# Start-up phase: sharing the weight-split work between the Pool and Vector engines, and finer waits in the first projected chunk

A Trainium2 kernel in raw Bass, reviewed for correctness before it was run.

## The reference

~~~python
import jax, jax.numpy as jnp
from jax import lax
import numpy as np
D_MODEL = 1024
BATCH = 1
SEQ = 1024
DEPTH = 1
DEC_BATCH = 8
DEC_SEQ = 8
PAST_LEN = 1024
PAGE_SIZE = 128
D_MIX = D_MODEL
HEAD_DIM = 64
H_GLA = (3 * D_MIX) // (8 * HEAD_DIM)
GLA_DK = HEAD_DIM // 2
GLA_DV = HEAD_DIM
GLA_LR = 16
GLA_GATE_NORM = 16.0
GLA_CHUNK = 64
GLA_W = H_GLA * GLA_DV
POOL_WIDTH = D_MIX // 4
POOL_WINDOWS = (2, 4, 8, 16)
POOL_GROUP = POOL_WIDTH // 4
POOL_HIST = 16 - 1
H_FOX = (3 * D_MIX) // (8 * HEAD_DIM)
FOX_W = H_FOX * HEAD_DIM
Q_BLOCK = 128
N_META = 16
EPS = 1e-6
SPLIT_SIZES = (H_GLA * GLA_DK, H_GLA * GLA_DK, GLA_W, GLA_LR, GLA_W,
               POOL_WIDTH, POOL_WIDTH,
               FOX_W, FOX_W, FOX_W, H_FOX, FOX_W)
D_IN = sum(SPLIT_SIZES)
SPLIT_IDX = tuple(sum(SPLIT_SIZES[:i + 1]) for i in range(len(SPLIT_SIZES) - 1))
kernel_name = "hymba_gla_pool_fox_step"
def rmsnorm(x, g):
    xf = x.astype(jnp.float32)
    y = xf * lax.rsqrt(jnp.mean(xf * xf, axis=-1, keepdims=True) + EPS)
    return (y * g.astype(jnp.float32)).astype(x.dtype)
def mixer_inputs(h, pre, wi, w_up, b_gate, bf):
    B, T, _ = h.shape
    (gq, gk, gv, glr, gg, pv, pg, fq, fk, fv, ff, fg) = jnp.split(rmsnorm(h, pre) @ wi, SPLIT_IDX, axis=-1)
    f32 = jnp.float32
    q = gq.reshape(B, T, H_GLA, GLA_DK).astype(f32) * (GLA_DK ** -0.5)
    k = gk.reshape(B, T, H_GLA, GLA_DK).astype(f32)
    v = gv.reshape(B, T, H_GLA, GLA_DV).astype(f32)
    g = (jax.nn.log_sigmoid((glr @ w_up + b_gate).astype(f32)) / GLA_GATE_NORM).reshape(B, T, H_GLA, GLA_DK)
    fq = fq.reshape(B, T, H_FOX, HEAD_DIM)
    fk = fk.reshape(B, T, H_FOX, HEAD_DIM)
    fv = fv.reshape(B, T, H_FOX, HEAD_DIM)
    logf = jax.nn.log_sigmoid((ff + bf).astype(f32))
    return q, k, v, g, gg, pv, pg, fq, fk, fv, logf, fg
def gla_chunked(q, k, v, g, s0):
    B, T, H, _ = q.shape
    dv = v.shape[-1]
    c = GLA_CHUNK if T % GLA_CHUNK == 0 else T
    n = T // c
    def chunks(a):
        return a.reshape(B, n, c, H, a.shape[-1]).transpose(1, 0, 3, 2, 4)
    causal = jnp.tril(jnp.ones((c, c), dtype=bool))
    def step(s, inp):
        qc, kc, vc, gc = inp
        b = jnp.cumsum(gc, axis=2)
        qe = qc * jnp.exp(b)
        ke = kc * jnp.exp(-b)
        a = jnp.where(causal, jnp.einsum('bhtk,bhsk->bhts', qe, ke), 0.0)
        o = jnp.einsum('bhts,bhsv->bhtv', a, vc) + jnp.einsum('bhtk,bhkv->bhtv', qe, s)
        b_end = b[:, :, -1:, :]
        s_new = (jnp.exp(b_end[:, :, 0, :])[..., None] * s
                 + jnp.einsum('bhsk,bhsv->bhkv', kc * jnp.exp(b_end - b), vc))
        return s_new, o
    s, o = lax.scan(step, s0.astype(jnp.float32), (chunks(q), chunks(k), chunks(v), chunks(g)))
    return o.transpose(1, 0, 3, 2, 4).reshape(B, T, H, dv), s
def pool_mix(v, hist, pos0, pw, ps):
    B, T, C = v.shape
    P = POOL_HIST
    ext = jnp.concatenate([hist.astype(jnp.float32), v.astype(jnp.float32)], axis=1)
    c = jnp.concatenate([jnp.zeros((B, 1, C), jnp.float32), jnp.cumsum(ext, axis=1)], axis=1)
    end = c[:, P + 1:P + 1 + T]
    pos = pos0 + jnp.arange(T)
    means = []
    for gi, w in enumerate(POOL_WINDOWS):
        sl = slice(gi * POOL_GROUP, (gi + 1) * POOL_GROUP)
        cnt = jnp.minimum(pos + 1, w).astype(jnp.float32)[None, :, None]
        means.append((end[..., sl] - c[:, P + 1 - w:P + 1 - w + T, sl]) / cnt)
    d = (jnp.concatenate(means, axis=-1) - v.astype(jnp.float32)).reshape(B, T, 4, POOL_GROUP)
    y = jnp.einsum('btgc,gcd->btgd', d, pw.astype(jnp.float32)).reshape(B, T, C) * ps.astype(jnp.float32)
    return y, ext[:, -P:].astype(v.dtype)
def fox_attend(q, fq, pq, k, v, fk, pk):
    s = jnp.einsum('bqhd,bkhd->bhqk', q, k).astype(jnp.float32) * (HEAD_DIM ** -0.5)
    s = s + jnp.swapaxes(fq, 1, 2)[..., :, None] - jnp.swapaxes(fk, 1, 2)[..., None, :]
    s = jnp.where(pq[:, None] >= pk[None, :], s, -jnp.inf)
    p = jax.nn.softmax(s, axis=-1)
    return jnp.einsum('bhqk,bkhd->bqhd', p.astype(v.dtype), v)
def fox_prompt(q, k, v, F):
    B, L, H, d = q.shape
    pos = jnp.arange(L)
    m = slice(0, N_META)
    o_meta = fox_attend(q[:, m], F[:, m], pos[m], k[:, m], v[:, m], F[:, m], pos[m])
    T = L - N_META
    n_blk = T // Q_BLOCK
    def blocks(a):
        return jnp.swapaxes(a[:, N_META:].reshape((B, n_blk, Q_BLOCK) + a.shape[2:]), 0, 1)
    pq = pos[N_META:].reshape(n_blk, Q_BLOCK)
    o_real = lax.map(lambda blk: fox_attend(blk[0], blk[1], blk[2], k, v, F, pos), (blocks(q), blocks(F), pq))
    o_real = jnp.swapaxes(o_real, 0, 1).reshape(B, T, H, d)
    return jnp.concatenate([o_meta, o_real], axis=1)
def mixer_output(h, o_gla, gg, o_pool, pg, o_fox, fg, gla_g, wo, post):
    B, T, _ = h.shape
    dt = h.dtype
    o_gla = rmsnorm(o_gla, gla_g).reshape(B, T, GLA_W).astype(dt)
    y = jnp.concatenate([o_gla * jax.nn.silu(gg),
                         o_pool.astype(dt) * jax.nn.silu(pg),
                         o_fox.reshape(B, T, FOX_W).astype(dt) * jax.nn.silu(fg)], axis=-1) @ wo
    return h + rmsnorm(y, post)
def prompt_layer(h, pre, wi, w_up, b_gate, gla_g, pw, ps, bf, wo, post):
    B = h.shape[0]
    q, k, v, g, gg, pv, pg, fq, fk, fv, logf, fg = mixer_inputs(h, pre, wi, w_up, b_gate, bf)
    m = slice(0, N_META)
    r = slice(N_META, None)
    s0 = jnp.zeros((B, H_GLA, GLA_DK, GLA_DV), jnp.float32)
    o_m, s_m = gla_chunked(q[:, m], k[:, m], v[:, m], g[:, m], s0)
    o_r, s_gla = gla_chunked(q[:, r], k[:, r], v[:, r], g[:, r], s_m)
    o_gla = jnp.concatenate([o_m, o_r], axis=1)
    o_pool, hist = pool_mix(pv, jnp.zeros((B, POOL_HIST, POOL_WIDTH), pv.dtype), 0, pw, ps)
    o_fox = fox_prompt(fq, fk, fv, jnp.cumsum(logf, axis=1))
    h = mixer_output(h, o_gla, gg, o_pool, pg, o_fox, fg, gla_g, wo, post)
    return h, fk, fv, logf, s_gla, hist
def sample_layer(h, k_pages, v_pages, lf_pages, page_table, s_gla, hist, pre, wi, w_up, b_gate, gla_g, pw, ps, bf, wo, post):
    B, T, _ = h.shape
    q, k, v, g, gg, pv, pg, fq, fk, fv, logf, fg = mixer_inputs(h, pre, wi, w_up, b_gate, bf)
    past = page_table.shape[1] * k_pages.shape[1]
    o_gla, s_new = gla_chunked(q, k, v, g, s_gla)
    o_pool, hist_new = pool_mix(pv, hist, past, pw, ps)
    kp = k_pages[page_table].reshape(B, past, H_FOX, HEAD_DIM)
    vp = v_pages[page_table].reshape(B, past, H_FOX, HEAD_DIM)
    lp = lf_pages[page_table].reshape(B, past, H_FOX).astype(jnp.float32)
    F = jnp.cumsum(jnp.concatenate([lp, logf], axis=1), axis=1)
    keys = jnp.concatenate([kp.astype(fk.dtype), fk], axis=1)
    vals = jnp.concatenate([vp.astype(fv.dtype), fv], axis=1)
    pos = jnp.arange(past + T)
    o_fox = fox_attend(fq, F[:, past:], pos[past:], keys, vals, F, pos)
    h = mixer_output(h, o_gla, gg, o_pool, pg, o_fox, fg, gla_g, wo, post)
    return h, fk, fv, logf, s_new, hist_new
def setup_inputs(seed: int = 0) -> dict:
    key = jax.random.key(seed)
    ks = jax.random.split(key, 24)
    n_pages = PAST_LEN // PAGE_SIZE
    n_used = DEC_BATCH * n_pages
    n_phys = (n_used * 5) // 4
    nrm = jax.random.normal
    page_table = jax.random.permutation(ks[0], n_phys)[:n_used].reshape(DEC_BATCH, n_pages).astype(jnp.int32)
    fox_bias_base = jnp.linspace(1.0, 4.0, H_FOX)[None, :]
    return {
        "x_prompt": nrm(ks[1], (BATCH, SEQ, D_MODEL), jnp.float32),
        "x_sample": nrm(ks[2], (DEC_BATCH, DEC_SEQ, D_MODEL), jnp.float32),
        "cache_fox_k": nrm(ks[3], (DEPTH, n_phys, PAGE_SIZE, H_FOX, HEAD_DIM), jnp.float32),
        "cache_fox_v": nrm(ks[4], (DEPTH, n_phys, PAGE_SIZE, H_FOX, HEAD_DIM), jnp.float32),
        "cache_fox_logf": jax.nn.log_sigmoid(2.0 + 0.5 * nrm(ks[5], (DEPTH, n_phys, PAGE_SIZE, H_FOX), jnp.float32)),
        "state_gla": 0.5 * nrm(ks[6], (DEPTH, DEC_BATCH, H_GLA, GLA_DK, GLA_DV), jnp.float32),
        "state_pool": nrm(ks[7], (DEPTH, DEC_BATCH, POOL_HIST, POOL_WIDTH), jnp.float32),
        "page_table": page_table,
        "meta_tokens": nrm(ks[8], (N_META, D_MODEL), jnp.float32),
        "norm_pre": 1.0 + 0.05 * nrm(ks[9], (DEPTH, D_MODEL), jnp.float32),
        "norm_post": 1.0 + 0.05 * nrm(ks[10], (DEPTH, D_MODEL), jnp.float32),
        "w_in": nrm(ks[11], (DEPTH, D_MODEL, D_IN), jnp.float32) * D_MODEL ** -0.5,
        "gla_w_up": nrm(ks[12], (DEPTH, GLA_LR, H_GLA * GLA_DK), jnp.float32) * GLA_LR ** -0.5,
        "gla_b_gate": 0.1 * nrm(ks[13], (DEPTH, H_GLA * GLA_DK), jnp.float32),
        "gla_norm": 1.0 + 0.05 * nrm(ks[14], (DEPTH, GLA_DV), jnp.float32),
        "pool_w": nrm(ks[15], (DEPTH, 4, POOL_GROUP, POOL_GROUP), jnp.float32) * POOL_GROUP ** -0.5,
        "pool_scale": 1.0 + 0.1 * nrm(ks[16], (DEPTH, POOL_WIDTH), jnp.float32),
        "fox_b_f": fox_bias_base + 0.3 * nrm(ks[17], (DEPTH, H_FOX), jnp.float32),
        "w_out": nrm(ks[18], (DEPTH, D_MIX, D_MODEL), jnp.float32) * D_MIX ** -0.5,
    }
def reference(x_prompt, x_sample, cache_fox_k, cache_fox_v, cache_fox_logf, state_gla, state_pool, page_table,
              meta_tokens, norm_pre, norm_post, w_in, gla_w_up, gla_b_gate, gla_norm, pool_w, pool_scale,
              fox_b_f, w_out):
    B, _, D = x_prompt.shape
    meta = jnp.broadcast_to(meta_tokens.astype(x_prompt.dtype)[None], (B, N_META, D))
    h_p = jnp.concatenate([meta, x_prompt], axis=1)
    h_s = x_sample
    kp_l, vp_l, lfp_l, sgp_l, spp_l = [], [], [], [], []
    ks_l, vs_l, lfs_l, sgs_l, sps_l = [], [], [], [], []
    for l in range(DEPTH):
        w = (norm_pre[l], w_in[l], gla_w_up[l], gla_b_gate[l], gla_norm[l], pool_w[l], pool_scale[l],
             fox_b_f[l], w_out[l], norm_post[l])
        h_p, kp, vp, lfp, sgp, spp = prompt_layer(h_p, *w)
        h_s, ks, vs, lfs, sgs, sps = sample_layer(h_s, cache_fox_k[l], cache_fox_v[l], cache_fox_logf[l],
                                                  page_table, state_gla[l], state_pool[l], *w)
        kp_l.append(kp); vp_l.append(vp); lfp_l.append(lfp); sgp_l.append(sgp); spp_l.append(spp)
        ks_l.append(ks); vs_l.append(vs); lfs_l.append(lfs); sgs_l.append(sgs); sps_l.append(sps)
    return (h_p[:, N_META:], h_s,
            jnp.stack(kp_l), jnp.stack(vp_l), jnp.stack(lfp_l), jnp.stack(sgp_l), jnp.stack(spp_l),
            jnp.stack(ks_l), jnp.stack(vs_l), jnp.stack(lfs_l), jnp.stack(sgs_l), jnp.stack(sps_l))
_drawn_inputs = setup_inputs
def setup_inputs(seed=0):
    import zlib
    import numpy as np
    out = dict(_drawn_inputs(seed))
    spreads = {}
    factors = {'cache_fox_logf': 3.956}
    for name, (base, spread) in spreads.items():
        noise = np.random.default_rng([zlib.crc32(name.encode()), seed]).standard_normal(out[name].shape)
        drawn = base * np.exp(spread * noise) if base else spread * noise
        out[name] = __import__('jax').numpy.asarray(drawn.astype(out[name].dtype))
    for name, factor in factors.items():
        out[name] = (out[name] * factor).astype(out[name].dtype)
    return out
~~~

## The kernel before

This version passed the check below.

Parts that the change does not touch are left out, as marked.

~~~python
from contextlib import ExitStack
import concourse.bass as bass
from concourse import mybir
F32 = mybir.dt.float32
F32R = mybir.dt.float32r
BF16 = mybir.dt.bfloat16
I32 = mybir.dt.int32
ALU = mybir.AluOpType
ACT = mybir.ActivationFunctionType
AX = mybir.AxisListType
P = 128
D = 1024
KT = D // P
SEQ, NMETA = 1024, 16
NB, TS = 8, 8
LP = NMETA + SEQ
NS = NB * TS
NT = LP + NS
TH = NT // 3
NTILE = SEQ // P
H, HD = 6, 64
DK, DV = 32, 64
LR = 16
PAGE, NPAGE = 128, 8
PAST = PAGE * NPAGE
HIST = 15
CH = 64
NCH = SEQ // CH
EPS = 1e-6
GATE = 1.0 / 16.0
NEG = -1e30
SLOT = 384
W_GQ, W_GK, W_GV, W_LR, W_GG = 0, 192, 384, 768, 784
W_PV, W_PG, W_FQ, W_FK, W_FV, W_FF, W_FG = 1168, 1424, 1680, 2064, 2448, 2832, 2838
CHUNKS = [[(W_LR, 0, LR), (W_FF, LR, H)]]
# ... lines 36 to 45 left out
C_LF, C_GV, C_PV, C_GKA, C_GQA, C_QKB = 0, 1, 4, 6, 7, 8
C_FK, C_FV, C_GG, C_PG, C_FG = 9, 14, 17, 20, 22
NCHUNK = len(CHUNKS)
C_FQ = [12, 13, NCHUNK - 1]
GATES = list(range(C_GG, C_FG + 3))
GBLOCKS = [(NMETA + P * j, P) for j in range(NTILE)] + [(LP, NS), (0, NMETA)]
PIECES = [(NMETA, SLOT), (NMETA + SLOT, SLOT), (NMETA + 2 * SLOT, NT - NMETA - 2 * SLOT)]
# ... lines 53 to 72 left out
FIRST_COLS = [slice(0, NMETA + 2 * P), slice(NMETA + 2 * P, NMETA + 4 * P), slice(NMETA + 4 * P, NMETA + 6 * P),
              slice(NMETA + 6 * P, NT)]
FIRST_ROWS = [3, 5, 7, 9]
SCALED_DVE, SCALED_POOL = [0, 1, 2, 3, 4, 5, 6, 7], [8]
SQUARED_ACT, SQUARED_DVE = [0, 1, 2, 3, 4, 5, 7], [6, 8]
STEPS = {1: (1, 10), 4: (2, 24), 5: (17, 24), 6: (14, 24), 8: (12, 24), 13: (8, 20), 14: (12, 24), 16: (6, 24)}
SIDE = side_jobs()
# ... lines 80 to 84 left out
QUARTER = 256
QUARTERS = [(p, q) for p in range(3) for q in range(4)]
# ... lines 87 to 91 left out
SAMPLE_THIRDS = [(0, 344), (344, 688), (688, 1024)]
# ... lines 93 to 175 left out
PROJ = [NTILE] + list(range(NTILE))
SAMPLE, FIRST = ("proj", PROJ[0]), ("proj", PROJ[1])
TAIL = {(2, 2, 0): [("W", 0), ("W", 1), ("W", 2)], (2, 2, 1): [("W", 3), ("W", 4)], (2, 2, 3): [("X", 0), ("X", 1)],
        (2, 3, 1): [("X", 2), ("X", 3), ("W", 5), ("W", 6), ("Y", FIRST)], (2, 3, 3): [("X", 4), ("X", 5), ("W", 7)],
        (2, 3, 4): [("E", SAMPLE)]}
BEHIND_TURNS = {(2, 3, 4): [("S", SAMPLE), ("X", 6), ("X", 7)]}
EARLY_VALUES = 19
PLAN = plan()
RING = [k for c in range(NCHUNK) for k in SIDE[c]] + [k for t, k in PLAN if t == "R"]
RI = {k: i for i, k in enumerate(RING)}
NSIDE = sum(len(SIDE[c]) for c in range(NCHUNK))
SUSERS = [k for t, k in PLAN if t == "S"]
SF = {k: i for i, k in enumerate(SUSERS)}
def slot_of(user):
    return SF[user] % 2
OUT_USERS = [k for k in SUSERS if k[0] == "proj"]
OUT_OF_SLOT = {k: sum(slot_of(o) == slot_of(k) for o in OUT_USERS[:i + 1]) for i, k in enumerate(OUT_USERS)}
P1S = [k for k in SUSERS if k[0] == "P1"]
TS_ = [k[1:] for k in SUSERS if k[0] == "T"]
TI = {k: i for i, k in enumerate(TS_)}
EXPS = [k for t, k in PLAN if t == "M"]
EI = {k: i for i, k in enumerate(EXPS)}
assert [k for t, k in PLAN if t == "N"] == EXPS and [k for t, k in PLAN if t == "I"] == QUARTERS
def build(nc, a, o):
    with ExitStack() as ctx:
        def sb(name, shape, dt=F32):
            return ctx.enter_context(nc.sbuf_tensor(name, shape, dt))
        def sem(name):
            return ctx.enter_context(nc.semaphore(name))
        def stage(*tensors):
            with ExitStack() as s:
                return [s.enter_context(nc.sbuf_tensor(n, d, t)) for n, d, t in tensors]
        _, wol_a = stage(("pad_y", [P, 8 * NT], F32), ("wol_a", [P, 6, D], F32R))
        YF = sb("YF", [P, 14 * NT])
        Y = YF[:, 0:8 * NT].rearrange("p (s t) -> p s t", t=NT)
        QK = YF[:, 8 * NT:14 * NT].rearrange("p (s t) -> p s t", t=NT)
        xrows = YF[:, 0:9 * D].rearrange("p (t n) -> p t n", n=D)
        VR = sb("VR", [P, 10, 384])
# ... lines 214 to 250 left out
        PS = ctx.enter_context(nc.psum_tensor("PS", [P, 8, 512], F32))
# ... lines 252 to 265 left out
        GW = H * DK + 8
# ... lines 267 to 274 left out
        E = RA[:, :].rearrange("p (s t) -> p s t", t=NT)
# ... lines 276 to 288 left out
        HX = HIST + TS
# ... lines 290 to 312 left out
        nf_d = nc.dram_tensor("minus_F", [NB, H, PAST + TS], F32, kind="Internal").ap()
        nfp_d = nc.dram_tensor("minus_Fp", [H, LP], F32, kind="Internal").ap()
# ... lines 315 to 330 left out
        refined, xs_pool, gpre_full, gpre_done = sem("refined"), sem("xs_pool"), sem("gpre_full"), sem("gpre_done")
        xt_full, xhi_done, xlo_done = sem("xt_full"), sem("xhi_done"), sem("xlo_done")
        wg_done, whi_done, wlo_done = sem("wg_done"), sem("whi_done"), sem("wlo_done")
        low_high = sem("low_high")
# ... lines 335 to 457 left out
        XORDER = [NTILE] + list(range(NTILE))
# ... lines 459 to 471 left out
        def x_scaled(eng, i):
            if i in SCALED_POOL:
                eng.wait_ge(xs_pool, SCALED_POOL.index(i) + 1)
            else:
                eng.wait_ge(xs_done, SCALED_DVE.index(i) + 1)
        def w_scale(eng, c):
            if c >= NCHUNK:
                return
# ... lines 480 to 490 left out
        def low_out(t, rows=64):
            return PS[0:rows, (0, 5, 0, 1)[t], 0:FIRST_COLS[t].stop - FIRST_COLS[t].start]
        def w_low(eng, c):
            eng.wait_ge(whi_done, scaled_at(c))
            if c >= 2:
# ... lines 496 to 502 left out
        W_COUNT = []
# ... lines 504 to 653 left out
                m = P if t < NTILE else NS
                rows = slice(P * t, P * t + P)
                x, y = ((a["x_prompt"][0, rows], o["y_p"][0, rows]) if t < NTILE else
                        (a["x_sample"].rearrange("b t n -> (b t) n"), o["y_s"].rearrange("b t n -> (b t) n")))
                if n:
                    sp.wait_ge(y_done, 2 * n)
                sp.dma_start(xres[0:m, :], x).then_inc(d_xres, 16)
                for half in range(2):
                    cols = slice(D // 2 * half, D // 2 * half + D // 2)
                    sp.wait_ge(y_done, 2 * n + half + 1)
                    sp.dma_start(y[:, cols], zout[0:m, cols]).then_inc(d_y, 16)
            sp.wait_ge(d_y, 32 * len(PROJ))
            sp.wait_ge(d_k_out, 16 * 10)
            sp.wait_ge(d_state_out, 16 * NB)
            sp.wait_ge(d_pool_out, 16 * (NB + 1))
            sp.wait_ge(d_out, 16 * (3 + 1 + 2 + 10))
        @block.gpsimd
        def _(pool):
            g = pool
            n = [0]
            def link(ins):
                n[0] += 1
                ins.then_inc(pool_step, 1)
                g.wait_ge(pool_step, n[0])
            link(g.memset(wr[:, 0, :, LR + H:32], 0.0))
            g.memset(eps[:, :], EPS).then_inc(wz, 1)
            g.memset(w_up, 0.0).then_inc(wup_zero, 1)
            def keep(ap, pattern, base, mult, fill=0.0, op=ALU.is_ge, last=False):
                ins = g.affine_select(out=ap, in_=ap, compare_op=op, fill=fill, base=base, pattern=pattern,
                                      channel_multiplier=mult)
                if last:
                    ins.then_inc(consts_set, 1)
                else:
                    link(ins)
            g.dma_start(pidx[:, :], a["page_table"].rearrange("b (g a) -> (b g) a", a=1)).then_inc(d_idx, 16)
            g.dma_start(ptab[:, :], a["page_table"].rearrange("(a b) g -> a (b g)", a=1)).then_inc(d_ptab, 16)
            link(g.memset(one[:, :], 1.0))
            for m in (ident, identb):
                link(g.memset(m[:, :], 0.0))
                keep(m[:, :], [[-1, P]], 0, 1, 1.0, ALU.not_equal, last=m is identb)
            g.wait_ge(d_idx, 16)
            g.indirect_dma_start(QK[0:NS, 3, 0:PAGE * H], None,
                                 a["cache_fox_logf"][0].rearrange("g p h -> g (p h)"),
                                 bass.IndirectOffsetOnAxis(ap=pidx[:, 0:1], axis=0)).then_inc(d_lf, 16)
            w_scale(g, 1)
            w_scale(g, 0)
            for i in SCALED_POOL:
                t = XORDER[i]
                g.wait_ge(refined, i // 2 - 1)
                g.tensor_scalar(xrows[:, t, :], xrows[:, t, :], rstd[:, t:t + 1], refine[:, t:t + 1],
                                ALU.mult, ALU.mult).then_inc(xs_pool, 1)
            link(g.memset(pool_w[:, :, :], 0.0))
            link(g.memset(E[64:P, 5, :], 0.0))
            for i in range(4):
                r = slice(64 * (i % 2), 64 * (i % 2) + 64)
                g.dma_start(pool_w[r, i // 2, r], a["pool_w"][0, i]).then_inc(d_poolw, 16)
            g.wait_ge(xt_full, 2 * 9)
            w_low(g, 2)
            link(g.memset(reset, 1.0))
            link(g.memset(reset[:, 0:1], 0.0))
            link(g.memset(reset[:, NMETA:LP].rearrange("p (c t) -> p c t", t=CH)[:, :, 0:1], 0.0))
            link(g.memset(reset[:, LP:NT].rearrange("p (c t) -> p c t", t=TS)[:, :, 0:1], 0.0))
            g.memset(ones_row, 1.0).then_inc(consts_set, 1)
            link(g.memset(page_before[:, :], 1.0))
            pb = page_before[:, :].rearrange("p (b g) -> p b g", g=NPAGE)
            keep(pb, [[-NPAGE, NB], [0, NPAGE]], 0, 1)
            keep(pb, [[NPAGE, NB], [1, NPAGE]], -1, -1)
            link(g.memset(head_of[:, :], 1.0))
            keep(head_of[:, :], [[-DK, 4]], 0, 1)
            keep(head_of[:, :], [[DK, 4]], DK - 1, -1)
            link(g.memset(causal[:, :], 1.0))
            keep(causal[:, :], [[1, CH]], CH, -1)
            keep(causal[0:CH, :], [[1, CH]], 0, -1, last=True)
            link(g.memset(causal_s[:, :], 1.0))
            cs = causal_s[:, :].rearrange("p (b t) -> p b t", t=TS)
            keep(cs, [[TS, NB], [1, TS]], 0, -1)
            keep(cs, [[-TS, NB], [0, TS]], 0, 1)
            link(g.memset(same_seq[:, :], 1.0))
            keep(same_seq[:, :], [[-TS, NB]], 0, 1)
            keep(same_seq[:, :], [[TS, NB]], TS - 1, -1)
            link(g.memset(block_mean[:, :], 0.0))
            for r in (slice(0, 64), slice(64, P)):
                link(g.memset(block_mean[r, r], 1.0 / DV))
            g.memset(pmax[:, :, :, :], -3e38).then_inc(pmax_low, 1)
            link(g.memset(mask_neg[:, :], 0.0))
            keep(mask_neg[:, :], [[-1, P]], 0, 1, NEG)
            link(g.memset(mask_new[:, :], 0.0))
            keep(mask_new[:, :], [[-1, TS]], 0, 1, NEG)
            link(g.memset(pick_q[:, :], 0.0))
            pq = pick_q[:, :].rearrange("p (h i q) -> p h i q", i=4, q=TS)[:, :, 0:2, :]
            keep(pq, [[0, 3], [0, 2], [1, TS]], 0, -1, 1.0, ALU.not_equal, last=True)
            v_cache = a["cache_fox_v"][0].rearrange("g p h d -> g p (h d)")
            def load_values(b, i):
                u = b % 2
                if b >= 2 and i == 0:
                    drained(g, ("s_attend", b - 2))
                for page in range(3 * i, min(3 * i + 3, NPAGE)):
                    g.dma_start(v_pages[u][:, page, :], cache_page(g, v_cache, NPAGE * b + page)).then_inc(d_v[u], 16)
                if i == 2:
                    new = VR[TS * b:TS * b + TS, NTILE, :]
                    g.dma_start(v_new[:, u, :], new).then_inc(d_v[u], 16)
            for c in range(3, NCHUNK):
                w_low(g, c)
                if c == EARLY_VALUES:
                    g.wait_ge(d_ptab, 16)
                    drained(g, ("fv_rows", 7))
                    drained(g, ("fv_rows", 8))
                    g.wait_ge(d_k_out, 16 * 10)
                    g.wait_ge(o_normed, 3)
                    for i in range(3):
                        load_values(0, i)
            g.wait_ge(in_full, NCHUNK)
            g.memset(sprob[:, :, :], 0.0).then_inc(sprob_zero, 1)
            g.memset(q_diag[:, :, :, :], 0.0).then_inc(qdiag_zero, 1)
            for i in range(3):
# ... lines 769 to 785 left out
        def _(act):
# ... lines 787 to 810 left out
            def x_high(i):
                for n_, parts in x_halves(i):
                    act.wait_ge(xt_full, n_)
                    for src, at in parts:
                        ins = act.activation(xh[at], src, ACT.Copy)
                    ins.then_inc(xhi_done, 1)
            def lf_high(t):
                cols = FIRST_COLS[t]
# ... lines 819 to 1086 left out
        def _(dve):
# ... lines 1088 to 1104 left out
                dve.tensor_scalar(f, f, -0.5, 1.5, ALU.mult, ALU.add).then_inc(refined, 1)
            def x_scale(i):
                t = XORDER[i]
                m = n_of(t)
                if i < 3:
                    dve.wait_ge(rms_done, i + 1)
                    rsqrt(rstd[0:m, t:t + 1], refine[0:m, t:t + 1])
                else:
                    if i % 2:
                        refine_two(i)
                    dve.wait_ge(refined, (i - 1) // 2)
                dve.tensor_scalar(xrows[0:m, t, :], xrows[0:m, t, :], rstd[0:m, t:t + 1], refine[0:m, t:t + 1],
                                  ALU.mult, ALU.mult).then_inc(xs_done, 1)
            def x_squares(i):
                t = XORDER[i]
                n_ = SQUARED_DVE.index(i)
                dve.wait_ge(d_x[t], 16)
                if n_:
                    dve.wait_ge(sqv_done, n_)
                dve.tensor_tensor_reduce(squares_v, xrows[:, t, :], xrows[:, t, :], 1.0, 0.0, ALU.mult, ALU.add,
                                         ssq[:, t:t + 1]).then_inc(sqv_done, 1)
            def x_low(i):
                for n_, parts in x_halves(i):
                    dve.wait_ge(xhi_done, n_)
                    for src, at in parts:
                        ins = dve.tensor_tensor(xl[at], src, xh[at].bitcast(F32), ALU.subtract)
                    ins.then_inc(xlo_done, 1)
            def lf_rest(t):
                cols = FIRST_COLS[t]
                dve.wait_ge(low_high, t + 1)
                dve.tensor_tensor(low_l[0:64, cols], low_out(t), low_h[0:64, cols].bitcast(F32), ALU.subtract
                                  ).then_inc(lf_low if t < 3 else in_free[0], 1)
            dve.wait_ge(gpre_full, 1)
            dve.tensor_copy(gpre[:, :], PS[:, 5, 0:KT]).then_inc(gpre_done, 1)
            x_scale(0)
            x_scale(1)
            x_scale(2)
            x_low(0)
            x_low(1)
            x_low(2)
            w_low(dve, 1)
            w_low(dve, 0)
            x_scale(3)
            x_scale(4)
            x_squares(6)
            x_low(3)
            x_low(4)
            x_scale(5)
            x_scale(6)
            lf_rest(0)
            x_squares(8)
            x_low(5)
            x_scale(7)
            x_low(6)
            lf_rest(1)
            x_low(7)
            x_low(8)
            lf_rest(2)
            w_scale(dve, 2)
            dve.wait_ge(consts_set, 1)
            dve.wait_ge(wup_zero, 1)
            dve.tensor_reduce(w_up[:, H * DK:H * DK + H, None], ident[0:64, 0:64].rearrange("p (i r) -> p r i", r=32)[:, LR:LR + H, :],
                              AX.X, ALU.add).then_inc(wup_sel, 1)
            dve.wait_ge(wup_high, 1)
            dve.tensor_tensor(wul[0:64, :], w_up, wuh[0:64, :].bitcast(F32), ALU.subtract).then_inc(wup_low, 1)
            def split_heads(j):
                c0, m = GBLOCKS[j]
                if j >= 2:
                    dve.wait_ge(ring_full, RI[("out", j - 2)] + 1)
                for g, r, n_ in ((0, P, 4), (1, 64, 2)):
                    ins = dve.tensor_tensor(q_heads[j % 2][0:r, 4 * g:4 * g + n_, 0:m],
                                            E[0:r, g, c0:c0 + m][:, None, :].to_broadcast([r, n_, m]),
                                            head_of[0:r, 0:n_, None].to_broadcast([r, n_, m]), ALU.mult)
                ins.then_inc(qheads_done, 1)
            def drain(key):
                kind = key[0]
                if kind == "page_prefix":
                    src = ring_ready(dve, key)
                    dve.wait_ge(page_scanned, H)
                    dve.scalar_tensor_tensor(out=page_F, in0=page_F, scalar=-1.0,
                                             in1=src[0:NS, 0:H, None].to_broadcast([NS, H, PAGE]),
                                             op0=ALU.mult, op1=ALU.subtract).then_inc(freed(key), 1)
                elif kind == "hist":
                    src = ring_ready(dve, key)
                    for i in range(2):
                        ins = dve.tensor_copy(hx[i][:, :, 0:HIST], src[:, 128 * i:128 * i + NB * HIST].rearrange(
                            "p (b t) -> p b t", b=NB))
                    ins.then_inc(freed(key), 1)
                elif kind == "state":
                    c = key[1]
                    src = ring_ready(dve, key)
                    if c >= 3 and c % 2:
                        split_heads((c + 1) // 2)
                    if c == 0:
                        dve.tensor_copy(gstate[:, 0, 0, :], src[:, 0:DV])
                        dve.tensor_copy(gstate[0:64, 0, 1, :], src[0:64, DV:2 * DV]).then_inc(freed(key), 1)
                        return
                    drained(dve, ("state", c - 1))
                    for g, r in ((0, P), (1, 64)):
                        ins = dve.scalar_tensor_tensor(out=gstate[0:r, c % 3, g, :], in0=gstate[0:r, (c - 1) % 3, g, :],
                                                       scalar=ebend[0:r, g, c:c + 1], in1=src[0:r, DV * g:DV * g + DV],
                                                       op0=ALU.mult, op1=ALU.add)
                    ins.then_inc(freed(key), 1)
                elif kind == "scores":
                    j = key[1]
                    src = ring_ready(dve, key)
                    for i in range(2):
                        r = slice(CH * i, CH * i + CH)
                        ins = dve.tensor_tensor(aT[r, j % 2, :, r], src[r, 0:384].rearrange("p (h t) -> p h t", h=H),
                                                causal[r, None, :].to_broadcast([CH, H, CH]), ALU.mult)
                    ins.then_inc(freed(key), 1)
                elif kind == "sample_scores":
                    src = ring_ready(dve, key)
                    dve.tensor_tensor(aT[0:NS, 0, :, 0:NS], src[0:NS, 0:384].rearrange("p (h t) -> p h t", h=H),
                                      causal_s[:, None, :].to_broadcast([NS, H, NS]), ALU.mult).then_inc(freed(key), 1)
                    dve.tensor_tensor(kd_seq.rearrange("p h (b k) -> p h b k", b=NB),
                                      kd_rows[0:NS, 8, :].rearrange("p (h k) -> p h k", h=H)[:, :, None, :].to_broadcast(
                                          [NS, H, NB, DK]),
                                      same_seq[:, None, :, None].to_broadcast([NS, H, NB, DK]), ALU.mult
                                      ).then_inc(kdseq_done, 1)
                elif kind == "fv_rows" and key[1] % 2:
                    m = GBLOCKS[key[1]][1]
                    src = ring_ready(dve, key)
                    if key[1] == 9:
                        dve.wait_ge(meta_zero, 1)
                    dve.tensor_copy(VR[0:m, key[1], :], src[0:m, 0:384]).then_inc(freed(key), 1)
                elif kind == "sample_q":
                    src = ring_ready(dve, key)
                    dve.wait_ge(ring_full, RI[("state", 0)] + 1)
                    link(dve.tensor_tensor(es_all, src[:, H * NS:H * NS + H * NB].rearrange("p (a i) -> p a i", i=4),
                                           head_of[:, None, :].to_broadcast([P, 2 * H, 4]), ALU.mult))
                    for j in range(2):
                        cols = slice(32 * j, 32 * j + 32)
                        ins = dve.tensor_tensor(
                            q_seq[:, :, cols].rearrange("p h (i t) -> p h i t", t=TS),
                            src[:, 0:H * NS].rearrange("p (h t) -> p h t", h=H)[:, :, cols].rearrange(
                                "p h (i t) -> p h i t", t=TS),
                            head_of[:, None, :, None].to_broadcast([P, H, 4, TS]), ALU.mult)
                    ins.then_inc(freed(key), 1)
                    link(dve.tensor_reduce(es[:, :, None], es_all, AX.X, ALU.add))
                elif kind == "sample_state":
                    j = key[1]
                    src = ring_ready(dve, key)
                    if j == 0:
                        dve.tensor_tensor(gstate_s, gstate_s, es.rearrange("p (h j) -> p j h", j=2)[
                            :, :, :, None].to_broadcast([P, 2, H, DV]), ALU.mult).then_inc(s0_scaled, 1)
                        dve.wait_ge(s0_scaled, 1)
                    part = gstate_s[:, j]
                    dve.tensor_tensor(part, part, src[:, 0:H * DV].rearrange("p (h v) -> p h v", h=H),
                                      ALU.add).then_inc(freed(key), 1)
            def store(c):
                src = chunk_psum(c)
                done = in_free[c % 2]
                if c == C_LF:
                    lf_rest(3)
                elif C_GV <= c < C_GV + 3:
                    dve.wait_ge(in_full, c + 1)
                    if c == 1:
                        for n_, cols in enumerate(FIRST_COLS):
                            ins = dve.tensor_copy(Y[:, 0, cols], first_out(n_))
                        ins.then_inc(done, 1)
                    else:
                        dve.tensor_copy(thirds(Y[:, c - C_GV, :]), src).then_inc(done, 1)
                elif c == C_GKA:
                    dve.wait_ge(in_full, c + 1)
                    dve.wait_ge(kd_exp, 2)
                    dve.tensor_tensor(thirds(E[:, 2, :]), thirds(E[:, 2, :]), src, ALU.mult)
                    dve.tensor_tensor(thirds(E[:, 4, :]), thirds(E[:, 4, :]), src, ALU.mult).then_inc(done, 1)
                elif c == C_GQA:
                    dve.wait_ge(in_full, c + 1)
                    dve.scalar_tensor_tensor(out=thirds(E[:, 0, :]), in0=src, scalar=DK ** -0.5,
                                             in1=thirds(E[:, 0, :]), op0=ALU.mult, op1=ALU.mult).then_inc(done, 1)
                elif c == C_QKB:
                    dve.wait_ge(in_full, c + 1)
                    dve.wait_ge(kb_moved, 1)
                    kb = QK[0:64, 4, :]
                    dve.tensor_tensor(E[0:64, 3, :], E[0:64, 3, :], kb, ALU.mult)
                    dve.tensor_tensor(E[0:64, 5, :], E[0:64, 5, :], kb, ALU.mult)
                    dve.scalar_tensor_tensor(out=thirds(E[0:64, 1, :]), in0=src[0:64], scalar=DK ** -0.5,
                                             in1=thirds(E[0:64, 1, :]), op0=ALU.mult, op1=ALU.mult).then_inc(done, 1)
                    dve.wait_ge(in_free[0], C_QKB // 2 + 1)
                    for x in (gstate[64:P, :, 1, :], q_heads[0][64:P, 4:H, :], q_heads[1][64:P, 4:H, :]):
                        dve.memset(x, 0.0)
                    dve.wait_ge(ring_full, RI[("pool", 1, 2)] + 1)
                    dve.memset(aT[:, :, :, :], 0.0)
                    split_heads(0)
                    split_heads(1)
                    dve.tensor_copy(repeat.rearrange("p h (i k) -> p h i k", i=4),
                                    ident[:, :].rearrange("p (h k) -> p h k", h=4)[:, :, None, :].to_broadcast([P, 4, 4, DK])
                                    ).then_inc(repeat_done, 1)
                elif c in GATES:
                    g = gtmp[GATES.index(c) % 2]
                    dve.wait_ge(gexp_done, GATES.index(c) + 1)
                    if c < C_FG:
                        y = Y[:, c - C_GG, NMETA:NT]
                        if c >= C_PG:
                            drained(dve, ("pool", 1, 2))
                            drained(dve, ("pool", 1, 1))
                        for t in range(3):
                            c0, c1 = max(TH * t, NMETA), TH * t + TH
                            yt = Y[:, c - C_GG, c0:c1]
                            ins = dve.tensor_tensor(yt, yt, src[:, t, c0 - TH * t:], ALU.mult)
                    else:
                        y = Y[:, 5 + c - C_FG, :]
                        if c == C_FG:
                            dve.wait_ge(ring_full, RI[("fv_rows", 9)] + 1)
                        ins = dve.tensor_copy(thirds(y), src)
                    ins.then_inc(done, 1)
                    link(dve.tensor_scalar(g, g, 1.0, None, ALU.add))
                    link(dve.reciprocal(g, g))
                    chunk_stored(dve, c)
                    dve.tensor_tensor(y, y, g if c >= C_FG else g[:, NMETA:NT], ALU.mult).then_inc(gated, 1)
# ... lines 1317 to 1414 left out
            for c in range(1, NCHUNK + 1):
                w_scale(dve, c + 2)
                store(c - 1)
                for key in SIDE[c - 1]:
# ... lines 1419 to 1529 left out
                    src = ring_ready(dve, key)
                    dve.tensor_scalar(s_rows, src[0:96, 0:P], rinv[0:96, u:u + 1], None, ALU.mult
                                      ).then_inc(freed(key), 1)
                elif key[0] == "s_outT":
                    src = ring_ready(dve, key)
                    c0 = LP + TS * key[1]
                    for i in range(2):
                        r = slice(64 * i, 64 * i + 64)
                        y = Y[r, 5:8, c0:c0 + TS]
                        ins = dve.tensor_tensor(y, y, src[r, 0:96].rearrange("p (g q) -> p g q", g=3)[
                            :, :, TS * i:TS * i + TS], ALU.mult)
                    ins.then_inc(freed(key), 1)
        @block.tensor
        def _(pe):
            pe.wait_ge(consts_set, 1)
            pe.wait_ge(scores_zero, 1)
            def product(out, parts, rhs_of):
                for k in range(KT):
                    sh, sl = parts(k)
                    mh, ml = rhs_of(k)
                    pe.matmul(out, sh, mh, start=(k == 0), stop=False)
                    pe.matmul(out, sh, ml, start=False, stop=False)
                    ins = pe.matmul(out, sl, mh, start=False, stop=(k == KT - 1))
                return ins
            def x_transposes(i):
                t = XORDER[i]
                m = n_of(t)
                x_scaled(pe, i)
                for half in range(2):
                    if i >= 3:
                        pe.wait_ge(xlo_done, 2 * x_before(i) + half + 1)
                    for n_ in range(4):
                        k = 4 * half + n_
                        ins = pe.transpose(PS[:, x_bank(i) + half, P * n_:P * n_ + m], xrows[0:m, t, P * k:P * k + P],
                                           ident[0:m, 0:m])
                    ins.then_inc(xt_full, 1)
            def low_rank(t):
                cols = FIRST_COLS[t]
                if t == 2:
                    pe.wait_ge(lf_low, 1)
                elif t == 0:
                    pe.wait_ge(whi_done, scaled_at(0))
                    pe.wait_ge(wlo_done, scaled_at(0))
                pe.wait_ge(xlo_done, 2 * FIRST_ROWS[t])
                for k in range(KT):
                    both = (low_out(t), wh[:, 0, k, 0:64], xh[:, k, cols])
                    rest = (low_out(t, 32), wh[:, 0, k, 0:32], xl[:, k, cols])
                    if k:
                        pe.matmul(*rest, start=False, stop=False)
                    ins = pe.matmul(*both, start=(k == 0), stop=(k == KT - 1))
                    if k == 0:
                        pe.matmul(*rest, start=False, stop=False)
                ins.then_inc(in_full if t == 3 else lf_full, 1)
            def first_chunk(t, rows_between=None):
                cols, out = FIRST_COLS[t], first_out(t)
                if t == 3:
                    pe.wait_ge(lf_low, 2)
                pe.wait_ge(xhi_done, 2 * FIRST_ROWS[t])
                for k in range(KT):
                    if t == 0 and k == 0:
                        pe.wait_ge(whi_half, 1)
                    elif t == 0 and k == 4:
                        pe.wait_ge(whi_done, scaled_at(1))
                    pe.matmul(out, wh[:, 1, k, :], xh[:, k, cols], start=(k == 0), stop=False)
                    if t:
                        pe.matmul(out, wl[:, 1, k, :], xh[:, k, cols], start=False, stop=False)
                if rows_between is not None:
                    x_transposes(rows_between)
                pe.wait_ge(xlo_done, 2 * FIRST_ROWS[t])
                for k in range(KT):
                    ins = pe.matmul(out, wh[:, 1, k, :], xl[:, k, cols], start=False, stop=(t > 0 and k == KT - 1))
                if t == 0:
                    pe.wait_ge(wlo_done, scaled_at(1))
                    for k in range(KT):
                        ins = pe.matmul(out, wl[:, 1, k, :], xh[:, k, cols], start=False, stop=(k == KT - 1))
                if t == 3:
                    ins.then_inc(in_full, 1)
            def keep_busy(n):
                for _ in range(n):
                    pe.matmul(PS[:, 3, 0:P], ident[:, :], ident[:, :], start=True, stop=True)
            def first_chunks():
                pe.wait_ge(d_gpre, 16)
                pe.transpose(PS[:, 5, 0:KT], gpre_rows, ident[0:KT, 0:KT]).then_inc(gpre_full, 1)
                keep_busy(10)
                x_transposes(0)
                keep_busy(4)
                x_transposes(1)
                keep_busy(2)
                x_transposes(2)
                keep_busy(3)
                first_chunk(0)
                low_rank(0)
                x_transposes(3)
                x_transposes(4)
                first_chunk(1)
                x_transposes(5)
                x_transposes(6)
                low_rank(1)
                first_chunk(2, 7)
                x_transposes(8)
                low_rank(2)
                low_rank(3)
                first_chunk(3)
            def project_in(c):
                pe.wait_ge(wlo_done, c + 1)
                pe.wait_ge(whi_done, c + 1)
                chunk_stored(pe, c - 2)
                jobs = SIDE[c - 1]
                first, last = STEPS.get(c - 1, (3, 3 * KT))
                given = 0
                for t in range(3):
                    cols = slice(TH * t, TH * t + TH)
                    m = chunk_width(c)
                    out = PS[0:m, 3 * (c % 2) + t, 0:TH]
                    for k in range(KT):
                        high, low = wh[:, c % 2, k, 0:m], wl[:, c % 2, k, 0:m]
                        pe.matmul(out, high, xh[:, k, cols], start=(k == 0), stop=False)
                        pe.matmul(out, high, xl[:, k, cols], start=False, stop=False)
                        ins = pe.matmul(out, low, xh[:, k, cols], start=False, stop=(k == KT - 1))
                        if (t, k) == (2, KT - 1):
                            ins.then_inc(in_full, 1)
                        step = KT * t + k + 1
                        upto = len(jobs) * (min(max(step, first), last) - first) // (last - first)
                        if upto < len(jobs):
                            upto -= (upto - given) % 2
                        for key in jobs[given:upto]:
                            side(key)
                        given = upto
# ... lines 1658 to 1977 left out
INPUTS = ["x_prompt", "x_sample", "cache_fox_k", "cache_fox_v", "cache_fox_logf", "state_gla", "state_pool",
          "page_table", "meta_tokens", "norm_pre", "norm_post", "w_in", "gla_w_up", "gla_b_gate", "gla_norm",
          "pool_w", "pool_scale", "fox_b_f", "w_out"]
OUTPUTS = [("y_p", (1, SEQ, D)), ("y_s", (NB, TS, D)), ("fox_kp", (1, 1, LP, H, HD)), ("fox_vp", (1, 1, LP, H, HD)),
# ... lines 1982 to 1984 left out
def kernel(**inputs):
# ... lines 1986 to 1990 left out
    for name in INPUTS:
        x = np.ascontiguousarray(inputs[name])
        arrays[f"in_{name}_dram"] = x
        a[name] = nc.dram_tensor(f"in_{name}_dram", x.shape, mybir.dt.from_np(x.dtype), kind="ExternalInput").ap()
    for name, shape in OUTPUTS:
        o[name] = nc.dram_tensor(f"out_{name}_dram", shape, F32, kind="ExternalOutput").ap()
# ... lines 1997 to 2000 left out
~~~

## The change

The change shortens the path from the first projected chunks to chunk 2. The low half of chunk 2's weights is now computed on the Vector engine just before the last low-rank remainder, instead of on the slower Pool engine, and chunk 2's scaling moves one step earlier. The tensor engine also starts each piece of the first chunk once the first four K-tiles of the newest row tile are split, and waits for the other four only at `k == 4`.

~~~diff
--- before.py
+++ after.py
@@ -707,9 +707,8 @@
             for i in range(4):
                 r = slice(64 * (i % 2), 64 * (i % 2) + 64)
                 g.dma_start(pool_w[r, i // 2, r], a["pool_w"][0, i]).then_inc(d_poolw, 16)
             g.wait_ge(xt_full, 2 * 9)
-            w_low(g, 2)
             link(g.memset(reset, 1.0))
             link(g.memset(reset[:, 0:1], 0.0))
             link(g.memset(reset[:, NMETA:LP].rearrange("p (c t) -> p c t", t=CH)[:, :, 0:1], 0.0))
             link(g.memset(reset[:, LP:NT].rearrange("p (c t) -> p c t", t=TS)[:, :, 0:1], 0.0))
@@ -1158,10 +1157,10 @@
             x_low(6)
             lf_rest(1)
             x_low(7)
             x_low(8)
+            w_scale(dve, 2)
             lf_rest(2)
-            w_scale(dve, 2)
             dve.wait_ge(consts_set, 1)
             dve.wait_ge(wup_zero, 1)
             dve.tensor_reduce(w_up[:, H * DK:H * DK + H, None], ident[0:64, 0:64].rearrange("p (i r) -> p r i", r=32)[:, LR:LR + H, :],
                               AX.X, ALU.add).then_inc(wup_sel, 1)
@@ -1255,8 +1254,9 @@
             def store(c):
                 src = chunk_psum(c)
                 done = in_free[c % 2]
                 if c == C_LF:
+                    w_low(dve, 2)
                     lf_rest(3)
                 elif C_GV <= c < C_GV + 3:
                     dve.wait_ge(in_full, c + 1)
                     if c == 1:
@@ -1583,10 +1583,12 @@
             def first_chunk(t, rows_between=None):
                 cols, out = FIRST_COLS[t], first_out(t)
                 if t == 3:
                     pe.wait_ge(lf_low, 2)
-                pe.wait_ge(xhi_done, 2 * FIRST_ROWS[t])
+                pe.wait_ge(xhi_done, 2 * FIRST_ROWS[t] - 1)
                 for k in range(KT):
+                    if k == 4:
+                        pe.wait_ge(xhi_done, 2 * FIRST_ROWS[t])
                     if t == 0 and k == 0:
                         pe.wait_ge(whi_half, 1)
                     elif t == 0 and k == 4:
                         pe.wait_ge(whi_done, scaled_at(1))
@@ -1594,10 +1596,12 @@
                     if t:
                         pe.matmul(out, wl[:, 1, k, :], xh[:, k, cols], start=False, stop=False)
                 if rows_between is not None:
                     x_transposes(rows_between)
-                pe.wait_ge(xlo_done, 2 * FIRST_ROWS[t])
+                pe.wait_ge(xlo_done, 2 * FIRST_ROWS[t] - 1)
                 for k in range(KT):
+                    if k == 4:
+                        pe.wait_ge(xlo_done, 2 * FIRST_ROWS[t])
                     ins = pe.matmul(out, wh[:, 1, k, :], xl[:, k, cols], start=False, stop=(t > 0 and k == KT - 1))
                 if t == 0:
                     pe.wait_ge(wlo_done, scaled_at(1))
                     for k in range(KT):
~~~

## The check

The check is the build for the chip, then a run in the instruction-level simulator with its race detector on. The run must end, and the outputs must be finite and agree with the reference within bounds. The ways it can end:

A. it passes
B. a data race: two accesses to the same memory (SBUF, PSUM or DRAM) that nothing orders, a PSUM bank conflict among them
C. a semaphore race: a wait that different increments can meet, or an increment or clear that is not ordered with a wait and can change what the wait sees
D. deadlock or hang: instructions wait on each other for ever, whether the build finds the cycle, the simulator stops, or the run times out
E. NaN or inf turns up in an output or on the way
F. wrong values: finite, but they differ from the reference by more than the check allows
G. a read of memory that was never written or still holds another tile's data, or an access out of bounds
H. the build refuses the kernel: no space, an operand or instruction that the hardware rules do not allow, or a check of the builder such as low-precision accumulation
I. the chip stops the program with an error

## The review, before the run

**Half waits in `first_chunk`.** ACT increments `xhi_done` once per half of a row tile, and DVE does the same with `xlo_done`. Both run in `x_halves` order. `x_transposes` puts k 0..3 in the first half and k 4..7 in the second.
- With `FIRST_ROWS = [3, 5, 7, 9]`, the new thresholds are 5, 9, 13 and 17 for k < 4, then 6, 10, 14 and 18 at `k == 4`.
- At 2R-1, every earlier tile is complete and the newest tile has k 0..3, which is what the matmuls read. While PE reads `xh[:, k<4]`, ACT writes only `xh[:, 4:8]`. The `xl` loop has the same shape.
- For t = 3 the waits are already met, because `low_rank(3)` waited for `xlo_done` 18.

**PSUM under the earlier start.** The matmuls into `first_out(t)` already began before the `xlo_done` wait, while DVE could still be reading the newest tiles' transpose banks. The output bank therefore cannot be one of those, and starting half a tile earlier adds no conflict. `first_chunk(3)` keeps its `lf_low` 2 wait.

**`w_scale(dve, 2)` before `lf_rest(2)`.** Pool's scalings of chunks 1 and 0 come first. DVE has already passed `w_low(dve, 0)`, which waits for `whi_done` at `scaled_at(0)`, and that high half needs Pool's scaling. The scaling order is kept.

**Deadlock.** `w_low(dve, 2)` needs ACT's high half of chunk 2. That needs `low_rank(3)` to finish and `w_scale(dve, 2)`, both earlier than this point. `lf_rest(3)` waits only for `low_high` 4. `w_scale(dve, 3)` now precedes `w_low(dve, 2)` on DVE; with at least two weight slots it needs `w_low` 1 or 0, not 2. No cycle is visible.

**Pool memsets after the removed call.** They lose the `whi_done` wait inside `w_low(g, 2)`. `g.wait_ge(xt_full, 2 * 9)` remains and covers `xrows`. A constant aliasing something live until `low_rank(3)` would be a data race, but nothing shown suggests one.

**Data of chunk 2's low weights.** PE reads `wl[:, 0]` in `project_in(2)` after `wlo_done` 3, `whi_done` 3 and `chunk_stored(pe, 0)`. The last is met by `lf_rest(3)`, which follows `w_low(dve, 2)` on DVE. The values should be right.

**Count of `wlo_done`: the least trusted place.** Before, DVE gave increments 1 and 2 (chunks 1 and 0), and Pool gave all later ones in its own order. Now DVE gives chunk 2's and Pool starts at `for c in range(3, NCHUNK): w_low(g, c)`. `pe.wait_ge(wlo_done, c + 1)` for c = 2 needs 3, meant to be DVE's. Something must order Pool's chunk 3 increment after DVE's chunk 2 increment, or after that PE wait.

Pool's `w_low(g, 3)` visibly waits for `whi_done` 4, and probably for `in_full` 2.
- ACT's high half of chunk 3 needs `w_scale(dve, 3)`. The DVE loop issues `w_scale(dve, c + 2)` before `store(c - 1)`, hence before `w_low(dve, 2)`.
- `in_full` 2 comes from `first_chunk(3)`, which needs only `lf_low` 2 and the x splits. It also precedes PE's wait for 3.

Neither chain passes through `w_low(dve, 2)`. As the Trainium skill's "Trainium Architecture — The Big Picture" says, engines run separate streams ordered only by semaphores. The third count could formally come from Pool's chunk 3. In time DVE should be first, since `first_chunk(3)` runs 24 matmuls of 320 columns meanwhile, but a happens-before detector does not credit timing. The code avoids this pattern elsewhere, with separate `xs_done` and `xs_pool`.

It would be safe if the hidden body of `w_low` waits on `wlo_done`, or if ACT's high half of chunk 3 comes after a side job of `project_in(2)`. Neither is shown.

**Numerics.** The subtraction has the same operands on another engine. Nothing else changes.

Chances: A 0.37, B 0.08, C 0.45, D 0.05, E 0.01, F 0.02, G 0.01, H 0.01, I 0.00.

Forecast: C

## The result

The version failed with a semaphore race.

~~~text
SemaphoreRace: Pool (I-1443) increments semaphore 170:wlo_done from 3 to 4 and is not ordered after SP (I-84)'s wait for it >= 3, which can be met by DVE (I-3415) (incremented it to 3) and also by this update: on hardware the wait may pass after either.
~~~

## The repair

A later version passed the same check. Against the failing version:

~~~diff
--- before.py
+++ after.py
@@ -486,18 +486,20 @@
                 eng.tensor_tensor(w, w, gpre[:, ks, None].to_broadcast([P, ks.stop - ks.start, m]), ALU.mult
                                   ).then_inc(done, 1)
         def first_out(t):
             n_, col = ((3, 0), (4, 0), (4, 2 * P), (5, 0))[t]
             return PS[:, n_, col:col + FIRST_COLS[t].stop - FIRST_COLS[t].start]
         def low_out(t, rows=64):
             return PS[0:rows, (0, 5, 0, 1)[t], 0:FIRST_COLS[t].stop - FIRST_COLS[t].start]
         def w_low(eng, c):
             eng.wait_ge(whi_done, scaled_at(c))
+            if c == 3:
+                eng.wait_ge(wlo_done, 3)
             if c >= 2:
                 eng.wait_ge(in_full, c - 1)
             m = chunk_width(c)
             low = wh[:, 0, :, 32:64] if c == C_LF else wl[:, c % 2, :, 0:m]
             eng.tensor_tensor(low, wr[:, c % 2, :, 0:m], wh[:, c % 2, :, 0:m].bitcast(F32),
                               ALU.subtract).then_inc(wlo_done, 1)
         block = ctx.enter_context(nc.Block())
         w_src = a["w_in"][0].rearrange("(k p) n -> p k n", p=P)
         W_COUNT = []
~~~

## Why

**The fault.** `wlo_done` is one counter with two producers. Every `w_low` call ends in `.then_inc(wlo_done, 1)`, and a wait reads the total as "the low halves so far are done".

Counting the calls after the change:
- DVE runs `w_low(dve, 1)` and `w_low(dve, 0)`, giving 1 and 2.
- DVE runs the new `w_low(dve, 2)` in `store` for `C_LF`, giving 3.
- Pool now starts at `for c in range(3, NCHUNK)`, and its `w_low(g, 3)` gives 4.

These match the message: DVE (I-3415) took the semaphore to 3, and Pool (I-1443) took it from 3 to 4.

Nothing makes DVE's third increment precede Pool's first. The body of `w_low`, visible in the repair's context lines, waits for `whi_done` at `scaled_at(c)` and `in_full` at `c - 1`.
- For c = 3 that is `in_full` 2, which `first_chunk(3)` posts. On PE this comes before `project_in(2)`, whose wait for `wlo_done` 3 would have carried the order.
- The `whi_done` wait needs ACT's high half of chunk 3, and so `w_scale(dve, c + 2)` with c = 1. DVE issues that ahead of `store(0)`, and so ahead of `w_low(dve, 2)`.

Formally, then, Pool could make the third increment. A wait for 3 could pass while chunk 2's low half is unfinished. In the run DVE came first, but the checker judges order, not timing.

**Why the old version passed.** There the handover from DVE to Pool lay between chunk 0 and chunk 2. Pool's `w_low(g, 2)` waited for `in_full` 1, posted by `low_rank(3)`. Earlier in PE's stream, `low_rank(0)` and `first_chunk(0)` wait for `wlo_done` at `scaled_at(0)` and `scaled_at(1)`. The order of the first two counts therefore came through PE. It also came through `w_scale(dve, 2)`, which DVE issued after both of its low halves and which chunk 2's high half needs. Moving the handover one chunk later moved it past both covers.

**The repair.** `if c == 3: eng.wait_ge(wlo_done, 3)` makes Pool's first increment follow DVE's third. Only Pool calls `w_low` with c = 3 in the printed code, and Pool makes the later increments in its own order. Count 3 can now come only from chunk 2's subtraction, and any count of 3 or more implies that it is done.

This is a cure, not a silencing: the meaning of the count is restored. It closes no cycle in the lines shown, because `w_low(dve, 2)` needs `in_full` 1 and chunk 2's high half, neither of which depends on Pool's chunk 3. The later version passed.

The split waits at `k == 4` in `first_chunk` and the earlier `w_scale(dve, 2)` have nothing to do with the fault. The repair leaves both as they were.

**Not settled.** The waiter named is SP (I-84), whose code is left out. A wait before reloading slot 0 of `wr` for chunk 4 would fit the count, but that is inference. Whether the checker would also have objected to PE's wait for 3 is not shown. A separate semaphore for DVE's low halves should also work, with the waits on `wlo_done` renumbered to match (not run).

## On a chip

It could do harm: the tool says "on hardware the wait may pass after either", and the Trainium skill's "Trainium Architecture — The Big Picture" says that engines run in parallel and synchronize only through semaphores. If Pool's chunk 3 finished first, SP would go on before chunk 2's low half was made, and if its wait guards the reload of `wr`, DVE could subtract from overwritten weights (an inference, since SP's code is left out). It needs DVE to lag until after `first_chunk(3)`, and in the run shown DVE came first.

## The review in hindsight

The forecast was right, and the deciding step was the count of `wlo_done`: "Something must order Pool's chunk 3 increment after DVE's chunk 2 increment, or after that PE wait." The review then followed both of Pool's waits back and found that "Neither chain passes through `w_low(dve, 2)`." Its guess that `w_low(g, 3)` waits for `in_full` 2 is confirmed by the repair's context lines. The first of the two conditions it named for safety, a wait on `wlo_done` inside `w_low`, is what the repair adds.

It tied the race to PE's wait for 3, while the tool named SP's wait for the same count. SP's wait lies in lines left out, so this is no fault of the reading.

One thing would have made the case firmer. The old handover could be compared with the new one: `in_full` 1 carried PE's earlier waits on `wlo_done`, and `in_full` 2 is posted before PE's wait for 3. That comparison uses `low_rank`, `first_chunk` and `project_in` as printed, apart from the guessed `in_full` wait in `w_low`.

## What to carry to other kernels

When work moves from one engine to another and both increment the same counting semaphore, write down which increment gives each count. At the handover, find the wait that makes the new producer's first increment follow the old producer's last. An order that held at the old handover may have come through a third engine's waits, and moving the handover by one step can lose it. Here a wait on the shared semaphore for the old producer's last count, placed before the new producer's first increment, restored the meaning of the count. Check also that the old producer makes no later increment and that the new wait closes no cycle.
